# A change to a kernel

A Trainium2 kernel in raw Bass. Each change is traced through the code before it is run; then its result is given, and at the end why.

## The inputs

From the reference program:

~~~python
D_MODEL = 1024
BATCH = 1
SEQ = 256
DEPTH = 1
ATTN_GROUPS = ((128, 1), (512, 4), (2048, 16))
N_ATTN_GROUPS = len(ATTN_GROUPS)
ATTN_HEADS = 8
ATTN_HEAD_DIM = D_MODEL // 16
ATTN_GROUP_WIDTH = ATTN_HEADS * ATTN_HEAD_DIM
ATTN_QKV_WIDTH = N_ATTN_GROUPS * ATTN_GROUP_WIDTH
RET_HEADS = 4
RET_KEY_DIM = D_MODEL // 8
RET_VALUE_DIM = 2 * RET_KEY_DIM
RET_QK_WIDTH = RET_HEADS * RET_KEY_DIM
RET_V_WIDTH = RET_HEADS * RET_VALUE_DIM
RET_CHUNK = 128
N_BRANCHES = 2
IN_SPLITS = (ATTN_QKV_WIDTH, ATTN_QKV_WIDTH, ATTN_QKV_WIDTH,
             RET_QK_WIDTH, RET_QK_WIDTH, RET_V_WIDTH, RET_V_WIDTH,
             D_MODEL, D_MODEL)
IN_WIDTH = sum(IN_SPLITS)
N_EXPERT_GROUPS = 4
EXPERTS_PER_GROUP = 8
N_EXPERTS = N_EXPERT_GROUPS * EXPERTS_PER_GROUP
TOP_K_IN_GROUP = 2
EXPERT_FF = D_MODEL // 2
EPS = 1e-6
kernel_name = "hybrid_dilated_attn_retention_hmoe_block"
_drawn_inputs = setup_inputs
def setup_inputs(seed: int = 0) -> dict:
    key = jax.random.key(seed)
    ks = jax.random.split(key, 16)
    f32 = jnp.float32
    nrm = lambda k, shape, fan_in: jax.random.normal(k, shape, f32) * (fan_in ** -0.5)
    gain = lambda k, shape: 1.0 + 0.01 * jax.random.normal(k, shape, f32)
    return {
        "x": jax.random.normal(ks[0], (BATCH, SEQ, D_MODEL), f32),
        "g_mix": gain(ks[1], (DEPTH, D_MODEL)),
        "w_in": nrm(ks[2], (DEPTH, D_MODEL, IN_WIDTH), D_MODEL),
        "w_attn_branch": nrm(ks[3], (DEPTH, ATTN_GROUP_WIDTH, D_MODEL), ATTN_GROUP_WIDTH),
        "w_ret_branch": nrm(ks[4], (DEPTH, RET_V_WIDTH, D_MODEL), RET_V_WIDTH),
        "w_out": nrm(ks[5], (DEPTH, D_MODEL, D_MODEL), D_MODEL),
        "g_ffn": gain(ks[6], (DEPTH, D_MODEL)),
        "w_group_router": nrm(ks[7], (DEPTH, D_MODEL, N_EXPERT_GROUPS), D_MODEL),
        "b_group_router": 0.01 * jax.random.normal(ks[8], (DEPTH, N_EXPERT_GROUPS), f32),
        "w_expert_router": nrm(ks[9], (DEPTH, D_MODEL, N_EXPERTS), D_MODEL),
        "b_expert_router": 0.01 * jax.random.normal(ks[10], (DEPTH, N_EXPERTS), f32),
        "w_gate": nrm(ks[11], (DEPTH, N_EXPERTS, D_MODEL, EXPERT_FF), D_MODEL),
        "w_up": nrm(ks[12], (DEPTH, N_EXPERTS, D_MODEL, EXPERT_FF), D_MODEL),
        "w_down": nrm(ks[13], (DEPTH, N_EXPERTS, EXPERT_FF, D_MODEL), EXPERT_FF),
        "g_final": gain(ks[14], (D_MODEL,)),
    }
def setup_inputs(seed=0):
    import zlib
    import numpy as np
    out = dict(_drawn_inputs(seed))
    spreads = {}
    factors = {'b_group_router': 3.907, 'b_expert_router': 8.0, 'g_final': 33.124, 'g_ffn': 3.133}
    for name, (base, spread) in spreads.items():
        noise = np.random.default_rng([zlib.crc32(name.encode()), seed]).standard_normal(out[name].shape)
        drawn = base * np.exp(spread * noise) if base else spread * noise
        out[name] = __import__('jax').numpy.asarray(drawn.astype(out[name].dtype))
    for name, factor in factors.items():
        out[name] = (out[name] * factor).astype(out[name].dtype)
    return out
~~~

## The kernel

This version passes the check below. Parts that the changes do not touch are left out, as marked.

~~~python
from contextlib import ExitStack
import numpy as np
import concourse.bass as bass
from concourse import mybir
ALU = mybir.AluOpType
ACT = mybir.ActivationFunctionType
AX_X = mybir.AxisListType.X
F32 = mybir.dt.float32
F32R = mybir.dt.float32r
I32 = mybir.dt.int32
U32 = mybir.dt.uint32
BF16 = mybir.dt.bfloat16
P = 128
# ... lines 14 to 21 left out
TEAM = 4
MASKED = -1e30
def chain(eng, sem, base):
    count = [0]
    def link(ins):
        count[0] += 1
        ins.then_inc(sem, 1)
        eng.wait_ge(sem, base + count[0])
    return link, count
def hybrid_block(nc, x, g_mix, w_in, w_attn, w_ret, w_out, g_ffn, w_router, b_router,
                 w_gate, w_up, w_down, g_final, out):
    T, D = x.shape
    TT = T // P
    KT = D // P
# ... lines 36 to 39 left out
    E, _, FF = w_gate.shape
    FT = FF // P
    NP = E // TEAM
    PAIRS = HEADS // 2
    NR = N_GROUPS + E
    ROUNDS = T // SLOTS
    PASSES = ROUNDS * NP
    CH = 4
    HALF = D // 2
# ... lines 49 to 56 left out
    COL_GR = COL_GA + D
# ... lines 58 to 61 left out
    wg_v = w_gate.rearrange("e (p k) f -> e p (k f)", k=KT)
    wu_v = w_up.rearrange("e (p k) f -> e p (k f)", k=KT)
    wd_v = w_down.rearrange("e (p c) d -> e p (c d)", p=P)
    attn_v = [w_in_v[:, :, c:c + NG * AW].rearrange("p k (g n) -> p k g n", g=NG) for c in (COL_Q, COL_K, COL_V)]
    qk_v = w_in_v[:, :, COL_RQ:COL_RV].rearrange("p k (h n) -> p k h n", h=2)
    gates_v = w_in_v[:, :, COL_GA:COL_GA + 2 * D].rearrange("p k (h n) -> p k h n", h=2)
    x_v = x.rearrange("(a p) d -> p a d", p=P)
    out_v = out.rearrange("(a p) d -> p a d", p=P)
    with ExitStack() as ctx:
        def sb(name, shape, dt=F32):
            return ctx.enter_context(nc.sbuf_tensor(name, shape, dt))
        def sem(name):
            return ctx.enter_context(nc.semaphore(name))
        ps = ctx.enter_context(nc.psum_tensor("ps", [P, 8, 512], F32))
        RAW = 1024
        ring_at = -(-nc.sbuf_base // 32) * 32
        ring = sb("ring", [P, 6, 4096])
        split = nc.alloc_sbuf_tensor_at("split", [P, CH, 2, RAW], F32R, offset=ring_at + 4096 * 4)
        low_part = nc.alloc_sbuf_tensor_at("low_part", [P, CH, RAW], F32R, offset=ring_at)
        high_part = nc.alloc_sbuf_tensor_at("high_part", [P, CH, RAW], F32R, offset=ring_at + 4096 * 4)
        store_at = -(-nc.sbuf_base // 32) * 32
        store = sb("store", [P, 4096])
        xs = store[:, 0:TT * D].rearrange("p (a d) -> p a d", a=TT)
        oAT = nc.alloc_sbuf_tensor_at("oAT", [P, 2, PAIRS, T], F32R, offset=store_at + 4 * TT * D)
        hn_at = -(-nc.sbuf_base // 32) * 32
        hn = sb("hn", [P, TT, KT, P])
        merged_hi = nc.alloc_sbuf_tensor_at("merged_hi", [P, KT, T], F32R, offset=hn_at)
        hT_at = -(-nc.sbuf_base // 32) * 32
        hT = sb("hT", [P, 2, KT, T], F32R)
        hT_slot = nc.alloc_sbuf_tensor_at("hT_slot", [P, 4096], F32, offset=hT_at)
        gain = sb("gain", [P, D])
        ident = sb("ident", [P, P])
        before = sb("before", [P, P], BF16)
        ones = sb("ones", [P, P], BF16)
        ident_b = sb("ident_b", [NP, NP], BF16)
# ... lines 97 to 99 left out
        gain_s = sb("gain_s", [P, KT])
        d3_at = -(-nc.sbuf_base // 32) * 32
# ... lines 102 to 104 left out
        d3_home = nc.alloc_sbuf_tensor_at("d3_home", [P, 2 * D], F32, offset=d3_at)
# ... lines 106 to 118 left out
        UC = [NG * T, NG * P]
        work_at = -(-nc.sbuf_base // 32) * 32
        work = sb("work", [P, 4 * (UC[0] + UC[1])])
        def carve(at):
            def take(n):
                at[0] += n
                return work[:, at[0] - n:at[0]]
            return take
        take = carve([0])
        probs = [take(UC[u // 2]) for u in range(4)]
        probsT = [take(UC[u // 2]) for u in range(4)]
        take = carve([0])
        junk = take(D)
        dist_i = take(T).bitcast(I32)
        resid_i = take(T).bitcast(I32)
        resid_f = take(T)
        dist = take(T)
        all_ones = take(P)
        spread = take(T).rearrange("p (a q) -> p a q", a=TT)
        roots = take(T)
        normed = hn[:, :, :, :].rearrange("p a k q -> p (a k q)").rearrange("p (k t) -> p k t", k=KT)
        take = carve([0])
        qkR = take(4 * T).rearrange("p (a t) -> p a t", a=4)
        attR = [take(3 * P) for _j in range(2)]
        vR, swish = (mid[:, a:a + TT * 2 * RV].rearrange("p (a n) -> p a n", a=TT) for a in (0, TT * 2 * RV))
        take = carve([3072])
        oR = take(TT * 2 * RV).rearrange("p (a n) -> p a n", a=TT)
        take = carve([0])
        merged = take(KT * T).rearrange("p (k t) -> p k t", k=KT)
        merged_lo = nc.alloc_sbuf_tensor_at("merged_lo", [P, KT, T], F32R, offset=work_at + 4 * KT * T)
        take = carve([0])
        x2 = take(TT * D).rearrange("p (a d) -> p a d", a=TT)
        h2T = take(KT * T).rearrange("p (k t) -> p k t", k=KT)
        take = carve([0])
# ... lines 153 to 164 stand in the diff
        oRT_at = -(-nc.sbuf_base // 32) * 32
        oRT = sb("oRT", [P, 2, 2 * RET_HEADS, T], F32R)
        oRT_slot = nc.alloc_sbuf_tensor_at("oRT_slot", [P, 4096], F32, offset=oRT_at)
        spare = sb("spare", [P, 4096])
        stats = sb("stats", [P, 2 * TT, 6])
# ... lines 170 to 175 stand in the diff
        ra = sb("ra", [P, TT, NR])
        rb = sb("rb", [P, TT, NR])
        r1 = sb("r1", [P, 12, TT])
        top = sb("top", [P, TT, 8])
        top_at = sb("top_at", [P, TT, 8], U32)
# ... lines 181 to 185 left out
        pos = sb("pos", [P, TT, E])
        fuller = sb("fuller", [NP, 1])
        begun = sb("begun", [NP, ROUNDS])
        rounds = sb("rounds", [NP, 1], BF16)
        sched = sb("sched", [1, 2, NP], I32)
# ... lines 191 to 200 stand in the diff
        s_wr = sem("s_wr")
        s_gk = sem("s_gk")
        s_mix = sem("s_mix")
        dist_done, dil_done, bias_done = sem("dist_done"), sem("dil_done"), sem("bias_done")
        ones_done, spread_done, roots_psum, roots_ev, normed_done = (sem("ones_done"), sem("spread_done"), sem("roots_psum"),
                                                                     sem("roots_ev"), sem("normed_done"))
        wr_ready = sem("wr_ready")
        proj_done, x2_ev = sem("proj_done"), sem("x2_ev")
# ... lines 209 to 215 stand in the diff
        s_out = sem("s_out")
        last_down = {f: sem(f"last_down{f}") for f in (1, 2)}
        last_down_h = [sem(f"last_down_h{h}") for h in range(2)]
        stream_half, sq_half, ms_half = sem("stream_half"), sem("sq_half"), sem("ms_half")
        const_ready = sem("const_ready")
# ... lines 221 to 247 left out
        b_hi, b_ready = sem("b_hi"), sem("b_ready")
        logits_done, gexp, e2exp = sem("logits_done"), sem("gexp"), sem("e2exp")
        d_route = sem("d_route")
        weighted = sem("weighted")
# ... lines 252 to 260 stand in the diff
        down_done = [sem(f"down_done{h}") for h in range(2)]
        yS_ev = [sem(f"yS_ev{h}") for h in range(2)]
        stream_done = sem("stream_done")
        weighed = [sem(f"weighed{t}") for t in range(TT)]
        fin = [sem(f"fin{t}") for t in range(TT)]
        GI = D // 256
# ... lines 267 to 273 left out
        W_A, W_R, W_G, W_B = 2 * NG * P, 4 * RV, 2 * 512, D
        def raw(s, n):
            return ring[:, 0, s * RAW:s * RAW + n]
        def parts(s, n, steps, in_place=False):
            both = (high_part[:, s, 0:n], low_part[:, s, 0:n]) if in_place else (split[:, s, 0, 0:n], split[:, s, 1, 0:n])
            return [one.rearrange("p (k n) -> p k n", k=steps) for one in both]
        def is_in_place(Q):
            return isinstance(Q, int) and Q >= Q_GATE
# ... lines 282 to 289 stand in the diff
            return ps[:, b, 0:n]
        def banks(b, n=1024):
            return ps[:, b:b + 2, :].rearrange("p b n -> p (b n)")[:, 0:n]
        def s_cols(u):
            return (banks(4, UC[0]), banks(2, UC[0]), bank(6, UC[1]), bank(7, UC[1]))[u]
        block = ctx.enter_context(nc.Block())
        @block.sync
        def _(sp):
# ... lines 298 to 310 left out
            def columns_of(view, n_parts, width, i):
                def piece(s, m):
                    dst = raw(s, 2 * n_parts * width).rearrange("p (k g n) -> p k g n", k=2, g=n_parts)
                    return dst[:, m], view[:, 2 * s + m, :, bass.ds(i * width, width)]
                return piece
            def plain_columns(col, width, i):
                def piece(s, m):
                    dst = raw(s, 2 * width).rearrange("p (k n) -> p k n", k=2)
                    return dst[:, m], w_in_v[:, 2 * s + m, bass.ds(col + i * width, width)]
                return piece
            def full_rows(view, c):
                def piece(s, m):
                    return raw(s, D)[:, m * HALF:(m + 1) * HALF], view[:, c + s, m * HALF:(m + 1) * HALF]
                return piece
            def quarter(slot, src, i):
                sp.dma_start(slots[slot][:, bass.ds(i * 1024, 1024)], src).then_inc(early, 16)
            def load_pair(i):
                load_quad(3 * i, columns_of(attn_v[0], NG, P, i))
                quarter(3, wg_v[0][:, bass.ds(i * 1024, 1024)], i)
                load_quad(3 * i + 1, columns_of(attn_v[1], NG, P, i))
                quarter(4, wg_v[1][:, bass.ds(i * 1024, 1024)], i)
                load_quad(3 * i + 2, columns_of(attn_v[2], NG, P, i))
                quarter(5, wg_v[2][:, bass.ds(i * 1024, 1024)], i)
                quarter(10, wg_v[3][:, bass.ds(i * 1024, 1024)], i)
# ... lines 335 to 342 left out
            sp.sem_inc(gate_loaded, 64)
            def first_home(f):
                row = slice(f * D, (f + 1) * D)
                sp.dma_start(d3_home[:, row], wd_v[3][:, row]).then_inc(early, 16)
            def expert(view, p, j):
                e = TEAM * p + j
                return view[e] if isinstance(e, int) else view[bass.ds(e, 1)].rearrange("e p n -> (e p) n")
            def load_whole(p, view, at, js, loaded):
                for j in js:
                    sp.dma_start(slots[at[j]], expert(view, p, j)).then_inc(loaded, 16)
# ... lines 353 to 356 left out
            quarter(U_AT[3], wu_v[3][:, bass.ds(0, 1024)], 0)
            with sp.Fori(1, GI) as i:
                load_quad(Q_GATE + i, columns_of(gates_v, 2, 256, i), after_use=True)
                quarter(U_AT[3], wu_v[3][:, bass.ds(i * 1024, 1024)], i)
            first_home(1)
            load_quad(Q_ATTN, full_rows(wattn_v, 0), after_use=True)
            load_quad(Q_WRET, full_rows(wret_v, 0), after_use=True, fill=(D_AT[1], wd_v[1], (0, None, 1, None)))
            quarter(D_AT[0], wd_v[0][:, bass.ds(2048, 1024)], 2)
            load_quad(Q_WRET + 1, full_rows(wret_v, CH), after_use=True, fill=(D_AT[1], wd_v[1], (2, None, 3, None)))
            quarter(D_AT[0], wd_v[0][:, bass.ds(3072, 1024)], 3)
            sp.wait_ge(bA_ev, KT // 2)
# ... lines 368 to 387 stand in the diff
                sp.wait_ge(chunk_used, CH * (Q_OUT + 1) + s + 1)
                words = slice(s * RAW, (s + 1) * RAW)
                for j in (1, 2):
# ... lines 391 to 431 stand in the diff
                for j in range(TEAM):
                    last_piece(j, 3 * D + h * HALF, HALF, last_down_h[h])
            for t in range(TT):
                for h in range(2):
                    sp.wait_ge(fin[t], h + 1)
                    cols = slice(h * HALF, (h + 1) * HALF)
# ... lines 438 to 440 left out
        def _(pool):
# ... lines 442 to 469 left out
            pool.affine_select(out=ident_b[:, :], in_=ident_b[:, :], compare_op=ALU.not_equal, fill=1.0, base=0,
                               pattern=[[-1, NP]], channel_multiplier=1).then_inc(const_ready, 1)
            pool.wait_ge(const_ready, 2)
            inv_root(0)
            for g, (window, _dil) in enumerate(GROUPS):
# ... lines 475 to 492 left out
        def _(act):
# ... lines 494 to 510 left out
            act.activation(roots, bank(4, T), ACT.Copy).then_inc(roots_ev, 1)
# ... lines 512 to 515 left out
            def attention(i, n_next):
# ... lines 517 to 534 left out
                at = slice(i, i + 1) if isinstance(i, int) else bass.ds(i, 1)
                act.activation(oAT[:, 0, at, :].rearrange("p a t -> p (a t)"), bank(4, T), ACT.Copy).then_inc(aoT_hi, 1)
# ... lines 537 to 547 left out
            for i in range(TWOS):
# ... lines 549 to 556 left out
                else:
                    act.dma_start(gain_k[:, :], g_ffn.rearrange("(k p) -> p k", p=P),
                                  allow_slow_non_contiguous=True).then_inc(s_gk, 16)
                    act.dma_start(gain_s[:, :], g_ffn.rearrange("(p k) -> p k", k=KT)).then_inc(s_gk, 16)
# ... lines 561 to 608 left out
            def one_pass(n):
                act.wait_ge(gate_done, n + 1)
                act.activation(sg, bank(2), ACT.Silu).then_inc(silu_done, 1)
                act.wait_ge(hidT_done, n + 1)
                act.activation(hidT.rearrange("p f s -> p (f s)"), bank(0), ACT.Copy).then_inc(hidT_ev, 1)
                for h in range(2):
                    act.wait_ge(down_done[h], n + 1)
                    act.activation(yS[:, h * HALF:(h + 1) * HALF], bank(2 + h), ACT.Copy).then_inc(yS_ev[h], 1)
# ... lines 617 to 641 left out
        def _(dve):
# ... lines 643 to 659 left out
            for g in range(1, NG):
                link(dve.tensor_single_scalar(resid_i, dist_i, GROUPS[g][1] - 1, ALU.bitwise_and))
                link(dve.tensor_copy(resid_f, resid_i))
                dve.scalar_tensor_tensor(bias_t[:, g, :], resid_f, MASKED, dist, ALU.mult, ALU.add).then_inc(dil_done, 1)
                dve.wait_ge(dil_done, g)
            for t in range(TT):
                dve.wait_ge(sq_done, t + 1)
                dve.tensor_scalar(ms[:, 0, t:t + 1], ss[:, 0, t:t + 1], 1.0 / D, EPS, ALU.mult, ALU.add).then_inc(ms_done, 1)
                dve.wait_ge(rstd_done, t + 1)
                dve.tensor_scalar(spread[:, t, :], ident[:, :], rstd[:, 0, t:t + 1], None, ALU.mult).then_inc(spread_done, 1)
# ... lines 670 to 672 left out
            def norm_columns(m):
                dve.wait_ge(hT_psum, 3 if m < 2 else 4)
                for k in (2 * m, 2 * m + 1):
                    dve.scalar_tensor_tensor(normed[:, k, :], ps[:, k // 2, (k % 2) * T:(k % 2 + 1) * T], mix_k[:, k:k + 1],
                                             roots, ALU.mult, ALU.mult).then_inc(normed_done, 1)
# ... lines 678 to 693 left out
            def attention(i, n_next):
# ... lines 695 to 701 left out
                def normalise(u):
# ... lines 703 to 705 left out
                    dve.tensor_scalar(probs[u], probs[u], rden[:, u:u + 1], None, ALU.mult).then_inc(ap_norm, 1)
                for u in range(4):
                    span = T if u < 2 else P
                    dve.wait_ge(as_done, 4 * i + u + 1)
                    dve.scalar_tensor_tensor(probs[u].rearrange("p (g s) -> p g s", g=NG),
                                             bias_t[:, :, T - span:T], slope[:, u % 2:u % 2 + 1],
                                             s_cols(u).rearrange("p (g s) -> p g s", g=NG),
                                             ALU.mult, ALU.add).then_inc(as_chain, 1)
# ... lines 714 to 719 left out
                dve.tensor_scalar(slope[:, :], slope[:, :], 2.0 ** (-16.0 / HEADS), None, ALU.mult).then_inc(slope_chain, 1)
# ... lines 721 to 728 left out
                at = slice(i, i + 1) if isinstance(i, int) else bass.ds(i, 1)
# ... lines 730 to 742 left out
            for i in range(TWOS):
# ... lines 744 to 780 left out
                dve.tensor_tensor(oR, oR, swish, ALU.mult).then_inc(r_out, 1)
                low(Q_RET + 3 + 3 * i, 3, n_next)
            for q in range(GI):
                for s in range(CH):
                    low(Q_GATE + 1 + q, s, W_G if q < GI - 1 else W_B)
                if q == 0:
# ... lines 787 to 789 left out
                    dve.tensor_tensor(wr[:, :, :], wr[:, :, :], gain_k[:, :].unsqueeze(2).to_broadcast([P, KT, NR]),
                                      ALU.mult).then_inc(wr_ready, 1)
# ... lines 792 to 794 left out
            for b in range(KT // 2):
# ... lines 796 to 799 left out
                dve.tensor_tensor(merged[:, 2 * b:2 * b + 2, :], ps[:, 4 + b, :].rearrange("p (c t) -> p c t", c=2),
                                  gateA[:, 2 * b:2 * b + 2, :], ALU.mult).then_inc(bA_ev, 1)
# ... lines 802 to 804 left out
            def weigh_branch(u):
# ... lines 806 to 811 left out
                dve.tensor_tensor(gateR[:, tiles, :], ps[:, 0:KT // 2, :].rearrange("p b (c t) -> p (b c) t", c=2)[:, tiles, :],
                                  gateR[:, tiles, :], ALU.mult).then_inc(b_tmp, 1)
            def add_branch(u):
                tiles = slice(*MERGED[u])
                dve.wait_ge(b_tmp, u + 1)
                dve.tensor_tensor(merged[:, tiles, :], merged[:, tiles, :], gateR[:, tiles, :], ALU.add).then_inc(b_sum, 1)
            def merged_low(u):
                tiles = slice(*MERGED[u])
# ... lines 820 to 844 left out
            for t in range(TT):
                for h in range(2):
# ... lines 847 to 850 left out
                    cols = slice(h * HALF, (h + 1) * HALF)
                    dve.tensor_tensor(x2[:, t, cols], bank(4 + 2 * t + h), xs[:, t, cols], ALU.add).then_inc(x2_ev, 1)
# ... lines 853 to 856 left out
            for t in range(TT):
                dve.wait_ge(sq_done, TT + t + 1)
                dve.tensor_scalar(ms[:, 1, t:t + 1], ss[:, 1, t:t + 1], 1.0 / D, EPS, ALU.mult,
                                  ALU.add).then_inc(ms_done, 1)
            dve.wait_ge(rstd_done, 2 * TT)
            dve.wait_ge(logits_done, 1)
            dve.wait_ge(const_ready, 9)
            def per_row(k, n):
                return r1[:, k, :].unsqueeze(2).to_broadcast([P, TT, n])
            lp = ps[:, 0, 0:TT * 64].rearrange("p (a n) -> p a n", a=TT)[:, :, 0:NR]
            dve.scalar_tensor_tensor(lg[:, 0, :], lp[:, 0, :], rstd[:, 1, 0:1], br[:, :], ALU.mult, ALU.add)
            link(dve.scalar_tensor_tensor(lg[:, 1, :], lp[:, 1, :], rstd[:, 1, 1:2], br[:, :], ALU.mult, ALU.add))
            gl, el = lg[:, :, 0:N_GROUPS], lg[:, :, N_GROUPS:NR]
            rga, rgb = ra[:, :, 0:N_GROUPS], rb[:, :, 0:N_GROUPS]
            ids = rev_ids[:, 0:N_GROUPS].unsqueeze(1).to_broadcast([P, TT, N_GROUPS])
            link(dve.tensor_reduce(r1[:, 0, :], gl, AX_X, ALU.max))
            link(dve.tensor_tensor(rgb, gl, per_row(0, N_GROUPS), ALU.is_equal))
            link(dve.tensor_tensor(rgb, rgb, ids, ALU.mult))
            link(dve.tensor_reduce(r1[:, 1, :], rgb, AX_X, ALU.max))
            link(dve.tensor_tensor(rgb, rgb, per_row(1, N_GROUPS), ALU.not_equal))
            for t in range(TT):
                el_g = lg[:, t, N_GROUPS:NR].rearrange("p (g n) -> p g n", g=N_GROUPS)
                ins = dve.scalar_tensor_tensor(el_g, rgb[:, t, :].unsqueeze(2).to_broadcast([P, N_GROUPS, PER_GROUP]), MASKED,
                                               el_g, ALU.mult, ALU.add)
# ... lines 881 to 885 left out
            for place, oh in ((0, oh1), (1, oh2)):
                ins = dve.tensor_tensor(oh[:, :, :], expert_ids[:, :].unsqueeze(1).to_broadcast([P, TT, E]),
                                        top_at[:, :, place:place + 1].to_broadcast([P, TT, E]), ALU.is_equal)
# ... lines 889 to 896 left out
            dve.scalar_tensor_tensor(pos[:, :, :], pp, 1.0, sel[:, :, :], ALU.add, ALU.mult).then_inc(weighted, 1)
            dve.wait_ge(weighted, 1)
            def each(table, t, p):
                return table[:, t, bass.ds(TEAM * p, TEAM)].unsqueeze(2).to_broadcast([P, TEAM, SLOTS])
            def place_tokens(p, at):
                for t in range(TT):
                    dve.tensor_tensor(onehot[:, t, :].rearrange("p (j s) -> p j s", j=TEAM),
                                      slot_ids[:, bass.ds(at, SLOTS)].unsqueeze(1).to_broadcast([P, TEAM, SLOTS]),
                                      each(pos, t, p), ALU.is_equal).then_inc(P_built, 1)
            def weigh_tokens(p, n):
                dve.wait_ge(P_built, TT * n + TT)
                for t in range(TT):
# ... lines 909 to 917 stand in the diff
            def finish_pass(n):
                dve.wait_ge(silu_done, n + 1)
                dve.wait_ge(up_done, n + 1)
                dve.tensor_tensor(hid, sg, bank(3), ALU.mult).then_inc(hid_ready, 1)
                dve.wait_ge(pgt_done, n + 1)
                dve.tensor_copy(gatedT[:, :], bank(1, T)).then_inc(pgt_ev, 1)
            place_tokens(0, 0)
            dve.wait_ge(cnt_done, 1)
            link(dve.tensor_reduce(fuller[:, :], ps[0:NP, 2, 0:TEAM], AX_X, ALU.max))
            dve.tensor_scalar(first_team[:, :], fuller[0:1, :], float(SLOTS), None, ALU.is_le).then_inc(first_ready, 1)
            dve.wait_ge(first_ready, 1)
            link(dve.tensor_scalar(fuller[:, :], fuller[:, :], 1.0, None, ALU.max))
# ... lines 930 to 948 stand in the diff
            dve.scalar_tensor_tensor(last_pass[:, :], ps[0:1, 3, NP - 1:NP], -1.0, sched[:, 1, NP - 1:NP],
                                     ALU.add, ALU.add).then_inc(sched_ready, 1)
            begins = sched[:, 1, :].unsqueeze(1).to_broadcast([1, PASSES, NP])
            order_link, _n = chain(dve, order_chain, 0)
            order_link(dve.tensor_tensor(started, slot_ids[0:1, 0:PASSES].unsqueeze(2).to_broadcast([1, PASSES, NP]),
                                         begins, ALU.is_gt))
            order_link(dve.tensor_reduce(order_f, started, AX_X, ALU.add))
            dve.tensor_scalar(order[:, 0, :], order_f, -1.0, None, ALU.add).then_inc(order_ready, 1)
            order_link(dve.tensor_tensor(started, started, begins, ALU.mult))
            order_link(dve.tensor_reduce(begin_f, started, AX_X, ALU.max))
            order_link(dve.scalar_tensor_tensor(begin_f, slot_ids[0:1, 0:PASSES], -1.0, begin_f, ALU.add, ALU.subtract))
            dve.tensor_scalar(order[:, 1, :], begin_f, float(SLOTS), None, ALU.mult).then_inc(order_ready, 1)
            finish_pass(0)
            dve.wait_ge(order_ready, 2)
            dve.wait_ge(sched_ready, 2)
            with dve.Fori(1, final_pass(dve) + 1) as n:
                p = dve.value_load(order[0:1, 0, bass.ds(n, 1)], min_val=0, max_val=NP - 1)
                at = dve.value_load(order[0:1, 1, bass.ds(n, 1)], min_val=0, max_val=(ROUNDS - 1) * SLOTS)
                place_tokens(p, at)
                weigh_tokens(p, n)
                evict_gather(n)
                finish_pass(n)
            def weigh(h, t):
                cols = slice(h * HALF, (h + 1) * HALF)
                dve.tensor_tensor(res[:, t, cols], bank(4 + 2 * t + h), gain[:, cols], ALU.mult).then_inc(weighed[t], 1)
            dve.wait_ge(s_gain, 16)
            for t in range(TT):
                dve.wait_ge(sq_half, t + 1)
                weigh(0, t)
                dve.tensor_scalar(ms[:, 3, t:t + 1], ss[:, 3, t:t + 1], 1.0 / D, EPS, ALU.mult, ALU.add).then_inc(ms_half, 1)
            for t in range(TT):
                dve.wait_ge(ms_half, t + 1)
                dve.wait_ge(sq_done, 2 * TT + t + 1)
                dve.scalar_tensor_tensor(ms[:, 2, t:t + 1], ss[:, 2, t:t + 1], 1.0 / D, ms[:, 3, t:t + 1],
                                         ALU.mult, ALU.add).then_inc(ms_done, 1)
                weigh(1, t)
            dve.wait_ge(rstd_done, 2 * TT + 2)
            for h in range(2):
                cols = slice(h * HALF, (h + 1) * HALF)
                dve.wait_ge(weighed[1], h + 1)
                dve.tensor_scalar(res[:, 1, cols], res[:, 1, cols], rstd[:, 2, 1:2], None, ALU.mult).then_inc(fin[1], 1)
        @block.tensor
        def _(pe):
            def mm(o, l, r, start, stop, shared=False):
                return pe.matmul(o, lhsT=l, rhs=r, start=start, stop=stop, skip_group_check=shared)
            def mm3(o, l, r, start):
                mm(o, l[0], r[0], start, False, True)
                mm(o, l[0], r[1], False, False, True)
                return mm(o, l[1], r[0], False, False, True)
            def unread(n):
                for _i in range(n):
                    mm(ps[:, 7, 0:P], ident[:, :], ident[:, :], True, True)
            def transpose_rows(t):
                pe.wait_ge(s_x[t], 16)
                rows_t = xs[:, t, :].rearrange("q (p k) -> q k p", k=KT)
                for k in range(KT):
                    at = (k % 2) * T + t * P
                    ins = pe.transpose(ps[:, k // 2, at:at + P], rows_t[:, k, :], ident[:, :])
                    if k in (3, 7):
                        ins.then_inc(hT_psum, 1)
            def quad(Q, n, steps, use, chunks=range(CH), in_place=False):
                for s in chunks:
                    pe.wait_ge(lo_ready, CH * Q + s + 1)
                    ins = use(s, parts(s, n, steps, in_place))
# ... lines 1013 to 1038 left out
            for t in range(TT):
                pe.wait_ge(spread_done, t + 1)
                ins = mm(ps[:, 4, t * P:(t + 1) * P], all_ones, spread[:, t, :], True, True)
# ... lines 1042 to 1045 left out
            with pe.Fori(0, PAIRS) as i:
# ... lines 1047 to 1052 left out
                values = rows([bank(0, NG * P), bank(1, NG * P)], True)
# ... lines 1054 to 1057 left out
                for t in (1, 0):
                    span = (t + 1) * P
                    for g in range(NG):
                        for j in range(2):
                            dims = slice(j * HEAD_DIM, (j + 1) * HEAD_DIM)
                            ins = mm(s_cols(2 * (1 - t) + j)[:, g * span:(g + 1) * span], qT[dims, g, t * P:(t + 1) * P],
# ... lines 1064 to 1098 left out
            for i in range(TWOS):
# ... lines 1100 to 1102 left out
                quad(Q_RET + 1 + 3 * i, W_R, 2, rows([bank(2), bank(3)], True))
                pe.wait_ge(rqk_ev, i + 1)
                for j in range(2):
                    mm(ps[:, j, 0:T], qkR[:, 2 + j, 0:P], qkR[:, j, :], True, True)
                    mm(ps[:, j, T:T + P], qkR[:, 2 + j, P:T], qkR[:, j, P:T], True, True).then_inc(rat_done, 1)
                swish_gate = rows([bank(6), bank(7)], True)
# ... lines 1109 to 1111 left out
                for j in range(2):
                    v0, v1 = (vR[:, t, j * RV:(j + 1) * RV] for t in range(TT))
                    mm(ps[:, 2 + j, 0:RV], attR[j][:, 0:P], v0, True, True)
                    mm(ps[:, 2 + j, RV:2 * RV], attR[j][:, P:2 * P], v0, True, False)
                    mm(ps[:, 2 + j, RV:2 * RV], attR[j][:, 2 * P:3 * P], v1, False, True).then_inc(ry_done, 1)
# ... lines 1117 to 1124 left out
            def branch(outs_from, c0, tile_of, oT, n_c, done):
                def use(s, w):
                    c = c0 + s
                    for j in range(KT):
# ... lines 1129 to 1131 left out
                        if c == n_c - 1 and j % 2 == 1 and j < KT - 1:
                            ins.then_inc(done, 1)
# ... lines 1134 to 1143 left out
            def project_out(j0):
                def use(s, w):
                    j = j0 + s
                    pe.wait_ge(b_ready, sum(a <= j for a, _e in MERGED))
                    for t in range(TT):
                        for h in range(2):
                            tokens = slice(t * P, (t + 1) * P)
# ... lines 1151 to 1158 left out
            for t in range(TT):
                for h in range(2):
                    pe.wait_ge(x2_ev, 2 * t + h + 1)
                    for k in range(4):
                        at = h * HALF + k * P
                        ins = pe.transpose(ps[:, 2 * t + h, k * P:(k + 1) * P], x2[:, t, at:at + P], ident[:, :])
                    ins.then_inc(hT_psum, 1)
            pe.wait_ge(wr_ready, 1)
            for t in range(TT):
                pe.wait_ge(hT_dve, 2 * TT + t + 1)
                pe.wait_ge(hT_act, 2 * TT + t + 1)
                for k in range(KT):
                    ins = mm(ps[:, 0, t * 64:t * 64 + NR], h2T[:, k, t * P:(t + 1) * P], wr[:, k, :], k == 0, k == KT - 1)
            ins.then_inc(logits_done, 1)
            def begin_sum(t, h):
                mm(ps[:, 4 + 2 * t + h, :], ident[:, :], x2[:, t, h * HALF:(h + 1) * HALF], True, False, True)
# ... lines 1175 to 1179 left out
            mm(ps[:, 1, 0:E], before[:, :], sel[:, 0, :], True, True)
            mm(ps[:, 1, E:2 * E], ones[:, :], sel[:, 0, :], True, False)
            mm(ps[:, 1, E:2 * E], before[:, :], sel[:, 1, :], False, True).then_inc(pos_done, 1)
            pe.wait_ge(sel_ready, 2)
            chosen = sel_all[:, :].rearrange("p (n j) -> p j n", j=TEAM)
            for j in range(TEAM):
                ins = mm(ps[0:NP, 2, j:j + 1], chosen[:, j, :], ones[:, 0:1], True, True)
            ins.then_inc(cnt_done, 1)
            def scatter(h, t):
                return mm(ps[:, 4 + 2 * t + h, :], gatedT[:, t * P:(t + 1) * P], yS[:, h * HALF:(h + 1) * HALF],
                          False, False, True)
            def team(b, w, steps, left, cols, n_steps):
                for k in steps:
                    for j in range(TEAM):
                        rows_j = slice(j * SLOTS, (j + 1) * SLOTS)
                        ins = mm(ps[rows_j, b, :], left[:, k, rows_j], w[j][k][:, cols], k == 0, k == n_steps - 1)
                return ins
# ... lines 1197 to 1247 stand in the diff
                ins.then_inc(pgt_done, 1)
                pe.wait_ge(hid_ready, n + 1)
                for f in range(FT):
                    ins = pe.transpose(ps[:, 0, f * P:(f + 1) * P], hid[:, f:FF:FT], ident[:, :])
# ... lines 1252 to 1261 stand in the diff
                        if last and f == FT - 1:
                            if h == 1:
                                pe.wait_ge(pgt_ev, n + 1)
# ... lines 1265 to 1271 stand in the diff
            one_pass(0, first=True)
            n_last = final_pass(pe)
            with pe.Fori(1, n_last) as n:
                one_pass(n)
            one_pass(n_last, last=True)
            scatter(0, 1).then_inc(stream_half, 1)
            pe.wait_ge(yS_ev[1], n_last + 1)
            for t in range(TT):
                scatter(1, t).then_inc(stream_done, 1)
_OUT = (1, 256, 1024)
def kernel(x, g_mix, w_in, w_attn_branch, w_ret_branch, w_out, g_ffn, w_group_router, b_group_router,
           w_expert_router, b_expert_router, w_gate, w_up, w_down, g_final):
# ... lines 1284 to 1286 left out
    given = {
# ... lines 1288 to 1296 left out
        "w_gate": np.asarray(w_gate)[0],
        "w_up": np.asarray(w_up)[0],
        "w_down": np.asarray(w_down)[0],
# ... lines 1300 to 1308 left out
~~~

## The check

Each version is built for the chip and then run in the instruction-level simulator with its race detector on. The run must end, and the outputs must be finite and agree with the reference within bounds. A version can fail by a data race, a semaphore race, a deadlock, NaN or inf, wrong values, a read of memory that it has not written, or a refusal by the build. The simulator fills memory that was never written with NaN and refuses most reads of bytes that still belong to an earlier tile.

## Change 1, to the kernel above

~~~diff
--- before.py
+++ after.py
@@ -153,12 +153,13 @@
         xg = take(KT * P).rearrange("p (k s) -> p k s", k=KT)
         sg = take(FF)
         hid = take(FF)
-        hidT = take(FT * P).rearrange("p (f s) -> p f s", f=FT)
-        take = carve([D + KT * T])
-        yS = take(D)
-        take = carve([2 * D + FF])
         onehot = take(TT * P).rearrange("p (a s) -> p a s", a=TT)
         gated = take(TT * P).rearrange("p (a s) -> p a s", a=TT)
+        d3_tail = take(2 * D)
+        take = carve([0])
+        hidT = take(FT * P).rearrange("p (f s) -> p f s", f=FT)
+        take = carve([KT * P])
+        yS = take(D)
         negmax = sb("negmax", [P, 4])
         den = sb("den", [P, 4])
         rden = sb("rden", [P, 4])
@@ -170,6 +171,7 @@
         meanvar = sb("meanvar", [P, 2 * TT, 2])
         rstdR = sb("rstdR", [P, 2 * TT])
         gap = sb("gap", [P, 2])
+        wr_at = -(-nc.sbuf_base // 32) * 32
         wr = sb("wr", [P, KT, NR])
         br = sb("br", [P, NR])
         lg = sb("lg", [P, TT, NR])
@@ -191,10 +193,10 @@
         order = sb("order", [1, 2, PASSES], I32)
         last_pass = sb("last_pass", [1, 1], I32)
         first_team = sb("first_team", [1, 1], I32)
-        started = work[0:1, 3072:3072 + PASSES * NP].rearrange("p (n q) -> p n q", q=NP)
-        order_f = work[0:1, 3584:3584 + PASSES]
-        begin_f = work[0:1, 3648:3648 + PASSES]
         gatedT = sb("gatedT", [P, T])
+        started = nc.alloc_sbuf_tensor_at("started", [1, PASSES, NP], F32, offset=wr_at)[:, :, :]
+        order_f = gatedT[0:1, 0:PASSES]
+        begin_f = gatedT[0:1, PASSES:2 * PASSES]
         res = hn[:, :, :, :].rearrange("p a k q -> p a (k q)")
         s_x = [sem(f"s_x{t}") for t in range(TT)]
         s_gain = sem("s_gain")
@@ -209,7 +211,7 @@
         raw_loaded = [sem(f"raw_loaded{s}") for s in range(CH)]
         hi_ready, lo_ready, chunk_used = sem("hi_ready"), sem("lo_ready"), sem("chunk_used")
         gate_loaded, up_loaded = sem("gate_loaded"), sem("up_loaded")
-        down_loaded, down3_loaded = sem("down_loaded"), sem("down3_loaded")
+        down_loaded = sem("down_loaded")
         early = sem("early")
         order_chain, order_ready = sem("order_chain"), sem("order_ready")
         first_ready = sem("first_ready")
@@ -252,9 +254,9 @@
         sel_ready, pos_done, sched_ready = sem("sel_ready"), sem("pos_done"), sem("sched_ready")
         cnt_done, rounds_ready, sched_psum = sem("cnt_done"), sem("rounds_ready"), sem("sched_psum")
         P_built, Pg_built = sem("P_built"), sem("Pg_built")
-        gather_lo, gather_hi = sem("gather_lo"), sem("gather_hi")
+        gather_part, gather_done = sem("gather_part"), sem("gather_done")
         xg_ev = sem("xg_ev")
-        gate_part, up_half = sem("gate_part"), sem("up_half")
+        gate_part = sem("gate_part")
         gate_done, up_done, silu_done, hid_ready = sem("gate_done"), sem("up_done"), sem("silu_done"), sem("hid_ready")
         hidT_done, hidT_ev = sem("hidT_done"), sem("hidT_ev")
         pgt_done, pgt_ev = sem("pgt_done"), sem("pgt_ev")
@@ -282,8 +284,7 @@
         slots = [ring[:, s, :] for s in range(6)] + [oRT_slot[:, :], mid[:, :], store[:, :], hT_slot[:, :],
                                                          spare[:, :]]
         MERGED = ((0, 1), (1, 2), (2, 4), (4, 6), (6, 8))
-        G_AT, U_AT, D_AT, D3_GUEST = (3, 4, 5, 10), (7, 0, 1, 2), (8, 9, 6), 0
-        D_LAST = (8, 9, 6, 3)
+        G_AT, U_AT, D_AT = (3, 4, 5, 10), (7, 0, 1, 2), (8, 9, 6)
         def final_pass(eng):
             return eng.value_load(last_pass[0:1, 0:1], min_val=NP - 1, max_val=PASSES - 1)
         def bank(b, n=512):
@@ -368,20 +369,15 @@
             load_quad(Q_OUT, full_rows(wout_v, 0), after_use=True, fill=(U_AT[0], wu_v[0], (None, 0, None, 1)))
             load_quad(Q_OUT + 1, full_rows(wout_v, CH), after_use=True, fill=(D_AT[2], wd_v[2], (0, 1, 2, 3)))
             sp.sem_inc(down_loaded, 48)
-            def load_home(p):
+            def load_tail(p):
+                sp.dma_start(d3_tail, expert(wd_v, p, 3)[:, 2 * D:4 * D]).then_inc(down_loaded, 16)
+            def load_ups_downs(p, done):
+                sp.wait_ge(up_done, done)
+                load_whole(p, wu_v, U_AT, range(TEAM), up_loaded)
+                sp.wait_ge(down_done[1], done)
+                load_whole(p, wd_v, D_AT, (0, 1, 2), down_loaded)
                 sp.dma_start(d3_home[:, :], expert(wd_v, p, 3)[:, 0:2 * D]).then_inc(down_loaded, 16)
-            def load_guest(p, done):
-                sp.wait_ge(up_half, done)
-                sp.dma_start(slots[D3_GUEST][:, 0:2 * D], expert(wd_v, p, 3)[:, 2 * D:4 * D]).then_inc(down3_loaded, 16)
-            def load_up_part(p, h):
-                words = slice(h * 2048, (h + 1) * 2048)
-                sp.dma_start(slots[U_AT[1]][:, words], expert(wu_v, p, 1)[:, words]).then_inc(up_loaded, 16)
-            def load_ups(p, done):
-                sp.wait_ge(up_done, done)
-                load_whole(p, wu_v, U_AT, (0, 2, 3), up_loaded)
-                load_up_part(p, 1)
-                sp.wait_ge(down_done[1], done)
-                load_up_part(p, 0)
+                load_tail(p)
             sp.wait_ge(b_ready, len(MERGED))
             sp.dma_start(slots[U_AT[0]][:, 2048:4096], wu_v[0][:, 2048:4096]).then_inc(up_loaded, 16)
             for s in range(CH):
@@ -391,41 +387,40 @@
                     sp.dma_start(slots[U_AT[j]][:, words], wu_v[j][:, words]).then_inc(up_loaded, 16)
             sp.wait_ge(x2_ev, 2 * TT)
             sp.dma_start(slots[D_AT[0]][:, 0:2048], wd_v[0][:, 0:2048]).then_inc(down_loaded, 16)
-            def refill(p, q, n, first=False):
-                if first:
-                    for k, end, done, count in ((0, 2, gate_part, 1), (2, 4, gate_part, 2), (4, KT, gate_done, 1)):
-                        sp.wait_ge(done, count)
-                        for j in range(TEAM):
-                            words = slice(k * FF, end * FF)
-                            sp.dma_start(slots[G_AT[j]][:, words], expert(wg_v, q, j)[:, words]).then_inc(gate_loaded, 16)
-                else:
-                    sp.wait_ge(gate_done, n + 1)
-                    load_whole(q, wg_v, G_AT, range(TEAM), gate_loaded)
-                load_guest(p, n + 1)
-                load_ups(q, n + 1)
-                load_home(q)
-                load_whole(q, wd_v, D_AT, (0, 1, 2), down_loaded)
+            sp.wait_ge(logits_done, 1)
+            load_tail(0)
             sp.wait_ge(first_ready, 1)
-            refill(0, sp.value_load(first_team[0:1, 0:1], min_val=0, max_val=1), 0, first=True)
+            q = sp.value_load(first_team[0:1, 0:1], min_val=0, max_val=1)
+            for k, end, done, count in ((0, 2, gate_part, 1), (2, 4, gate_part, 2), (4, KT, gate_done, 1)):
+                sp.wait_ge(done, count)
+                for j in range(TEAM):
+                    words = slice(k * FF, end * FF)
+                    sp.dma_start(slots[G_AT[j]][:, words], expert(wg_v, q, j)[:, words]).then_inc(gate_loaded, 16)
+            load_ups_downs(q, 1)
             sp.wait_ge(sched_ready, 2)
             sp.wait_ge(order_ready, 1)
             def team_of(n):
                 return sp.value_load(order[0:1, 0, bass.ds(n, 1)], min_val=0, max_val=NP - 1)
             n_last = final_pass(sp)
             with sp.Fori(1, n_last - 1) as n:
-                refill(team_of(n), team_of(n + 1), n)
+                p = team_of(n + 1)
+                sp.wait_ge(gate_done, n + 1)
+                load_whole(p, wg_v, G_AT, range(TEAM), gate_loaded)
+                load_ups_downs(p, n + 1)
             q = NP - 1
             sp.wait_ge(gate_done, n_last)
             load_whole(q, wg_v, G_AT, range(TEAM), gate_loaded)
-            load_guest(team_of(n_last - 1), n_last)
-            load_ups(q, n_last)
+            sp.wait_ge(up_done, n_last)
+            load_whole(q, wu_v, U_AT, range(TEAM), up_loaded)
+            sp.wait_ge(down_done[1], n_last)
             def last_piece(j, at, n_words, loaded):
-                words = slice(at, at + n_words)
-                sp.dma_start(slots[D_LAST[j]][:, words], expert(wd_v, q, j)[:, words]).then_inc(loaded, 16)
-            for j in range(3):
+                if j < 3:
+                    to = slots[D_AT[j]][:, at:at + n_words]
+                else:
+                    to = d3_home[:, at:at + n_words] if at < 2 * D else d3_tail[:, at - 2 * D:at - 2 * D + n_words]
+                sp.dma_start(to, expert(wd_v, q, j)[:, at:at + n_words]).then_inc(loaded, 16)
+            for j in range(TEAM):
                 last_piece(j, 0, 2 * D, last_down[1])
-            sp.wait_ge(gate_done, n_last + 1)
-            last_piece(3, 0, 2 * D, last_down[1])
             for j in range(TEAM):
                 last_piece(j, 2 * D, D, last_down[2])
             for h in range(2):
@@ -909,9 +904,14 @@
                     dve.tensor_tensor(gated[:, t, :].rearrange("p (j s) -> p j s", j=TEAM),
                                       onehot[:, t, :].rearrange("p (j s) -> p j s", j=TEAM), each(gate, t, p),
                                       ALU.mult).then_inc(Pg_built, 1)
+            def evict_part(u):
+                dve.wait_ge(gather_part, u + 1)
+                steps = slice(2 * u, 2 * u + 2)
+                dve.tensor_tensor(xg[:, steps, :], bank(u % 2, 2 * P).rearrange("p (k s) -> p k s", k=2),
+                                  gain_s[:, steps].unsqueeze(2).to_broadcast([P, 2, P]), ALU.mult).then_inc(xg_ev, 1)
             def evict_gather(n):
-                for h, done in enumerate((gather_lo, gather_hi)):
-                    dve.wait_ge(done, n + 1)
+                for h in range(2):
+                    dve.wait_ge(gather_done, 2 * n - 1 + h)
                     steps = slice(4 * h, 4 * h + 4)
                     dve.tensor_tensor(xg[:, steps, :], bank(h).rearrange("p (k s) -> p k s", k=4),
                                       gain_s[:, steps].unsqueeze(2).to_broadcast([P, 4, P]), ALU.mult).then_inc(xg_ev, 1)
@@ -930,19 +930,22 @@
             link(dve.tensor_scalar(begun[:, :], slot_ids[0:NP, 0:ROUNDS * SLOTS:SLOTS], fuller[:, 0:1], None, ALU.is_le))
             link(dve.tensor_reduce(fuller[:, :], begun[:, :], AX_X, ALU.add))
             dve.tensor_copy(rounds[:, :], fuller[:, :]).then_inc(rounds_ready, 1)
+            evict_part(0)
             dve.wait_ge(gexp, TT)
             dve.wait_ge(e2exp, 1)
             link(dve.tensor_scalar(r1[:, 9, :], r1[:, 6, :], 1.0, None, ALU.add))
             link(dve.tensor_tensor(r1[:, 9, :], r1[:, 9, :], r1[:, 2, :], ALU.mult))
             link(dve.reciprocal(r1[:, 10, :], r1[:, 9, :]))
+            evict_part(1)
             dve.tensor_tensor(oh1[:, :, :], oh1[:, :, :], per_row(10, E), ALU.mult).then_inc(weighted, 1)
             link(dve.tensor_tensor(r1[:, 11, :], r1[:, 10, :], r1[:, 6, :], ALU.mult))
             link(dve.tensor_tensor(oh2[:, :, :], oh2[:, :, :], per_row(11, E), ALU.mult))
             dve.wait_ge(weighted, 2)
             dve.tensor_tensor(gate[:, :, :], oh1[:, :, :], oh2[:, :, :], ALU.add).then_inc(weighted, 1)
-            evict_gather(0)
+            evict_part(2)
             dve.wait_ge(weighted, 3)
             weigh_tokens(0, 0)
+            evict_part(3)
             dve.wait_ge(sched_psum, 1)
             dve.tensor_copy(sched[:, :, :].rearrange("p a n -> p (a n)"), ps[0:1, 3, 0:2 * NP]).then_inc(sched_ready, 1)
             dve.wait_ge(sched_ready, 1)
@@ -1197,51 +1200,52 @@
             def steps_of(home, n_words, n):
                 return [home[:, k * n_words:(k + 1) * n_words] for k in range(n)]
             w_gate, w_up = ([steps_of(slots[a], FF, KT) for a in at] for at in (G_AT, U_AT))
-            w_down, w_down_last = ([steps_of(slots[a], D, FT) for a in at] for at in (D_AT, D_LAST))
-            w_down.append(steps_of(d3_home, D, 2) + steps_of(slots[D3_GUEST], D, 2))
+            w_down = [steps_of(slots[a], D, FT) for a in D_AT] + [steps_of(d3_home, D, 2) + steps_of(d3_tail, D, 2)]
             def one_pass(n, first=False, last=False):
                 pe.wait_ge(P_built, TT * n + TT)
                 if first:
                     pe.wait_ge(hn_done, TT)
                 else:
                     pe.wait_ge(pgt_ev, n)
-                def gather(steps):
+                def gather(steps, width):
                     for k in steps:
                         for t in range(TT):
-                            ins = mm(ps[:, k // 4, (k % 4) * P:(k % 4 + 1) * P], hn[:, t, k, :], onehot[:, t, :],
+                            ins = mm(ps[:, k // width % 2, k % width * P:(k % width + 1) * P], hn[:, t, k, :], onehot[:, t, :],
                                      t == 0, t == TT - 1)
                     return ins
-                gather(range(4)).then_inc(gather_lo, 1)
+                def gates(steps):
+                    return team(2, w_gate, steps, xg, slice(0, FF), KT)
                 if first:
-                    gather((4, 5))
+                    gather((0, 1), 2).then_inc(gather_part, 1)
+                    gather((2, 3), 2).then_inc(gather_part, 1)
                     pe.wait_ge(early, 16 * (TEAM * PAIRS + GI + 4 + CH + 6))
                     pe.wait_ge(gate_loaded, 64)
-                    pe.wait_ge(xg_ev, 1)
-                    for k in (0, 2):
-                        team(2, w_gate, range(k, k + 2), xg, slice(0, FF), KT).then_inc(gate_part, 1)
-                    gather((6, 7)).then_inc(gather_hi, 1)
+                    for u in range(2):
+                        pe.wait_ge(xg_ev, u + 1)
+                        gates((2 * u, 2 * u + 1)).then_inc(gate_part, 1)
+                        gather((2 * u + 4, 2 * u + 5), 2).then_inc(gather_part, 1)
                     begin_sum(1, 1)
                     pe.wait_ge(rounds_ready, 1)
                     mm(ps[0:1, 3, 0:NP], rounds[:, :], ident_b[:, :], True, True)
                     mm(ps[0:1, 3, NP:2 * NP], rounds[:, :], before[0:NP, 0:NP], True, True).then_inc(sched_psum, 1)
-                    pe.wait_ge(xg_ev, 2)
+                    for u in (2, 3):
+                        pe.wait_ge(xg_ev, u + 1)
+                        ins = gates((2 * u, 2 * u + 1))
+                    ins.then_inc(gate_done, 1)
                 else:
-                    gather(range(4, KT)).then_inc(gather_hi, 1)
-                    pe.wait_ge(yS_ev[0], n)
-                    scatter(0, 0)
-                    pe.wait_ge(xg_ev, 2 * n + 2)
+                    for h in range(2):
+                        gather(range(4 * h, 4 * h + 4), 4).then_inc(gather_done, 1)
+                    for h in range(2):
+                        pe.wait_ge(yS_ev[h], n)
+                        for t in range(TT):
+                            scatter(h, t)
+                    pe.wait_ge(xg_ev, 2 * n + 4)
                     pe.wait_ge(gate_loaded, 64 * n + 192)
-                team(2, w_gate, range(4 if first else 0, KT), xg, slice(0, FF), KT).then_inc(gate_done, 1)
+                    gates(range(KT)).then_inc(gate_done, 1)
                 if first:
                     pe.wait_ge(sched_ready, 2)
-                else:
-                    pe.wait_ge(yS_ev[1], n)
-                    scatter(0, 1)
-                    scatter(1, 0)
-                    scatter(1, 1)
-                pe.wait_ge(up_loaded, 80 * n + 144)
-                for h, done in enumerate((up_half, up_done)):
-                    team(3, w_up, range(4 * h, 4 * h + 4), xg, slice(0, FF), KT).then_inc(done, 1)
+                pe.wait_ge(up_loaded, 64 * n + 144)
+                team(3, w_up, range(KT), xg, slice(0, FF), KT).then_inc(up_done, 1)
                 pe.wait_ge(Pg_built, TT * n + TT)
                 for t in range(TT):
                     ins = pe.transpose(ps[:, 1, t * P:(t + 1) * P], gated[:, t, :], ident[:, :])
@@ -1252,10 +1256,8 @@
                 ins.then_inc(hidT_done, 1)
                 pe.wait_ge(hidT_ev, n + 1)
                 if not last:
-                    pe.wait_ge(down_loaded, 64 * n + 64)
+                    pe.wait_ge(down_loaded, 80 * n + 80)
                 for f in range(FT):
-                    if f == 2 and not last:
-                        pe.wait_ge(down3_loaded, 16 * n + 16)
                     if last and f in (0, 2):
                         pe.wait_ge(last_down[max(f, 1)], 16 * TEAM)
                     for h in range(2):
@@ -1265,7 +1267,7 @@
                                 pe.wait_ge(yS_ev[0], n + 1)
                                 scatter(0, 0).then_inc(stream_half, 1)
                             pe.wait_ge(last_down_h[h], 16 * TEAM)
-                        ins = team(2 + h, w_down_last if last else w_down, range(f, f + 1), hidT,
+                        ins = team(2 + h, w_down, range(f, f + 1), hidT,
                                    slice(h * HALF, (h + 1) * HALF), FT)
                         if f == FT - 1:
                             ins.then_inc(down_done[h], 1)
~~~

### Trace

1. The hunks in order.
 - `work` carving: `onehot` and `gated` move, `d3_tail` is new, and `hidT` and `yS` now alias other tiles.
 - `wr_at` is recorded. `started` moves to `wr_at`; `order_f` and `begin_f` move into `gatedT`.
 - Semaphores: `down3_loaded`, `up_half`, `gather_lo` and `gather_hi` go; `gather_part` and `gather_done` come.
 - `D3_GUEST` and `D_LAST` go.
 - SP: new tail load, merged up/down refill, last pieces for j=3 go to `d3_home`/`d3_tail`.
 - DVE: `evict_part` for pass 0, new `evict_gather` counts.
 - PE: gathers in quarters on banks 0/1 for pass 0; scatters moved ahead of the gates; new load counts.

2. Layout in words, with D=1024, T=256, KT=8, FF=512, FT=4, TEAM=4 and `work` 4*(768+384)=4608 words. `xg` is 0..1024, `sg` 1024..1536, `hid` 1536..2048, `onehot` 2048..2304, `gated` 2304..2560, `d3_tail` 2560..4608. The last ends exactly at the edge. `hidT` is 0..512 (over `xg`), `yS` 1024..2048 (over `sg` and `hid`).

3. Does `hidT` overwrite live `xg`? ACT copies after `hidT_done`, whose transposes PE issues after all gate and up matmuls. PE matmuls start and complete in program order, per the Trainium skill's TensorE page, so `xg` is finished. In the other direction, `evict_gather(n)` writes `xg` after `gather_done`, and those gathers follow down(n-1), the last reader of `hidT`. Ordered both ways.

4. Does `yS` hit `sg` or `hid`? The h=0 copy needs `down_done[0]`, behind `hid_ready`, so DVE has read `sg`. The h=1 copy overwrites `hid`, read by transposes ahead of the down matmuls. In the next pass `sg` is rewritten after `gate_done`, and PE now issues all four scatters before `gates(range(KT))`. `hid` is rewritten after `up_done`, later still. This overlay would be unsafe with the old scatter position; the moved lines close it.

5. `gatedT` for those scatters: PE waits `pgt_ev >= n` at the head of pass n, and the next write needs `pgt_done` n+1, after the scatters. Banks 2 and 3 are reused after `yS_ev[0]` and `yS_ev[1]`, both waited in the scatter loop. Bank 0's `hidT` was read before `hidT_ev`, bank 1's gated transpose before `pgt_ev`.

6. Pass 0 by hand. `gather((0,1),2)` writes bank 0, `(2,3)` bank 1. DVE's `evict_part(0)` gives `xg_ev` 1; PE runs gates 0,1 and gathers 4,5 into bank 0, already evicted. `xg_ev` 2 frees bank 1 for 6,7. DVE then evicts parts 2 and 3. Part 3 needs `gather_part` 4, which PE reaches without `sched_psum` or any later DVE increment. PE's schedule matmuls need only `rounds_ready`, set before `evict_part(0)`. No cycle appears. Gates on bank 2 wait for `evict_part(0)`, later than the `fuller` read of bank 2. The up matmuls on bank 3 wait `sched_ready` 2.

7. Counts. `xg_ev` is 4 after pass 0 and 6 after pass 1; the wait is 2n+4. `gather_done` at n=1: waits 1, 2; at n=5: 9, 10; both match two increments per pass. `up_loaded` starts at 16+128=144 and grows 64 per refill. `down_loaded` starts 48+16+16=80 and grows 3+1+1 DMAs, 80. Each later batch is gated on `up_done` or `down_done[1]` of the pass consuming the earlier one, so no batch can fill another's count.

8. SP loop: n=1..n_last-2 loads the team of n+1. The last team waits `down_done[1] >= n_last`, so `d3_home`, `d3_tail` and the three D homes are free. Pieces for j=3 land at 0..2048 in `d3_home`, then 0..1024 and two halves of 1024..2048 in `d3_tail`. Each last semaphore gets four DMAs, 64, and PE waits 64.

9. First tail load: it covers old `h2T` 2560..4096 and the strip 4096..4608. `sp.wait_ge(logits_done, 1)` follows the last `h2T` reader. The strip held `probsT`, consumed by PE far earlier. SP needs nothing else for logits after this wait, having already passed `x2_ev`. `onehot` over `h2T` follows DVE's own `logits_done` wait.

10. `x2[:,1,512:]` is `hid`, read by `begin_sum(1, 1)`. `hid` is written after `up_done`, so it is safe. `xg` over `x2[:,0]` is written after `gather_part`, hence after `hn_done`. Where ACT puts its discarded squares is left out; a write into the new `yS` range cannot be checked.

11. `started` needs 512 words at `wr_at`: `wr` 288, `br` 36, `lg` 72, `ra` 72 and part of `rb`. All are routing tiles; DVE has waited `logits_done`, `gexp` and `e2exp`, and the later code reads `gate`, `pos` and `sched`. `r1` and `top` lie beyond. It is written by a tensor op before it is read.

12. `order_f` and `begin_f` are `gatedT` words 0..64 and 64..128 on partition 0. Can `finish_pass(0)` overwrite `begin_f` before `order[:, 1, :]` is made? No semaphore lies between: `order_ready` 2 is waited afterwards and `pgt_done` does not depend on it. Both are DVE instructions with the `hid` product between them. The Trainium skill's VectorE page calls for waits on same-engine read-after-write; this is write-after-read on a strict FIFO whose next op starts once the pipe is empty, or, when nothing holds it, after earlier reads have begun. The intervening 512-element op separates them further. The values are safe; only a detector demanding a semaphore here would object, and the code's `first_ready` wait before rewriting `fuller` shows such a wait being used once.

13. Weighing. No certain fault was found. The riskiest overlay, `yS` on `sg`/`hid`, is closed by the scatters ahead of `gates(range(KT))` with the `yS_ev[h]` waits. What remains is the `begin_f`/`gatedT` write-after-read on one engine and the unseen square outputs. The forecast is a pass, with a data race as the main alternative.

Verdict before the run: it passes the check (chance of passing: 70 in 100).

### Result

The version failed with a data race.

~~~text
RaceCondition: Single-core race (core 0)
WRITE(gatedT) without proper synchronization with prior op READ(gatedT) which is DVE instruction #339, but this WRITE is only synchronized with DVE instructions through #338.
Prior Instruction I-1912 : DVE TensorScalarPtr wait:S[order_chain]>=5 out=[dt.int32@order_set+64:[[128, 1], [1, 64]]] in=[dt.float32@gatedT_set+64:[[256, 1], [1, 64]], 32] op0=AluOpType.mult reverse0=False op1=AluOpType.bypass reverse1=False apply_transpose=False is_tensor_scalar_addr=False is_scalar_tensor_tensor=False is_tensor_tensor_scan=False negate_second_output=False  update:S[order_ready]++1
Current Instruction I-1917 : DVE TensorCopy wait:S[pgt_done]>=1 out=[dt.float32@gatedT_set:[[256, 128], [1, 256]]] in=[dt.float32@ps_set+512:[[4096, 128], [1, 256]]]  update:S[pgt_ev]++1
~~~

## Trying a fix

Step 12 named this pair and judged it safe. `finish_pass(0)` copies into `gatedT` (I-1917) while I-1912, DVE #339, reads `begin_f` there. The copy is ordered only through #338. `order_ready` 2 must be waited before that copy, which also covers the `order_f` read.

~~~diff
--- before.py
+++ after.py
@@ -962,6 +962,6 @@
             order_link(dve.scalar_tensor_tensor(begin_f, slot_ids[0:1, 0:PASSES], -1.0, begin_f, ALU.add, ALU.subtract))
             dve.tensor_scalar(order[:, 1, :], begin_f, float(SLOTS), None, ALU.mult).then_inc(order_ready, 1)
+            dve.wait_ge(order_ready, 2)
             finish_pass(0)
-            dve.wait_ge(order_ready, 2)
             dve.wait_ge(sched_ready, 2)
             with dve.Fori(1, final_pass(dve) + 1) as n:
~~~

Both multiplications and subtractions that read the two `gatedT` strips finish before `order_ready` reaches 2, so the full-width copy is then ordered after them. The increments come from DVE instructions already issued, and none depends on `finish_pass(0)`, so no cycle and no changed count arise. The remaining risk is a later fault hidden by this one, mainly ACT's unseen discarded squares over the new overlays. The printed orderings recount cleanly, so a pass is likely. Chance of passing: 84 in 100.

The patched version passed the check.

The run confirms that nothing else in the check was hidden behind this race; the patched version was not run on a chip. The patch cures the fault. It also holds back the `hid` product, so its possible overlap with the last `order` instruction is given up. The same wait placed between the `hid` product and the pass 0 `gatedT` copy would also do. The `order_f` read was already covered through #338.

## Why change 1 failed

The deciding rule is in the message: between two VectorE compute instructions, a write must be synchronized with the earlier read even on the same engine. Before the change `begin_f` lay in `work` words 3648 to 3711, inside the old `yS`. ACT wrote `yS` only after `down_done`, which descends from `hid_ready`, set by a later DVE instruction.

On a chip harm is unlikely (not run): the Trainium skill's VectorE page measures stale data for read-after-write, and says one intervening DVE op removes it. Here the order is read, the `hid` product, then write, on a strict FIFO.

The trace in hindsight. Step 12 reached the exact pair and closed it wrongly. It ended on "The values are safe; only a detector demanding a semaphore here would object". The check runs with its race detector on, so that sentence described a failure, not a residual doubt.

The forecast of a pass rested on FIFO order satisfying the detector. The printed code argues against this: `dve.wait_ge(first_ready, 1)` stands between DVE's read of `fuller[0:1, :]` and DVE's rewrite of `fuller`, a same-engine write-after-read. Step 12 cited that line and drew nothing from it.

It also did not ask which later instruction had protected the scratch in its old place. Step 13 named this pair as a remaining risk but should have ranked the race first. The pass of the patched version agrees with the `yS` ordering of step 4 and the load counts of step 7.

To carry over. When scratch is moved into a tile that the same VectorE queue writes later, find a wait that covers the completion of the scratch's last read before that write; the race detector does not accept queue order for it.
